# Two transformer layers: latent and differential attention, each with a gated FFN

A Trainium2 kernel in Tile, and a series of changes to it. Each change is traced through the code, then its result is given.

The kernel runs 1024 tokens through two layers: latent attention with rotary keys, then differential attention, each followed by an output projection, layer norm and a gated FFN built from split products. Most matmul operands are stored as a high and a low F32R tile, and PE accumulates their products in PSUM banks of tags `s`, `m`, `t` and `o`, which ACT and VectorE empty. `attention` walks over heads and 128-row blocks, scoring a few blocks ahead of `turn` (transposes) and `mix` (the value product), while `fill` places other work into numbered slots. Tile derives semaphores from the data accesses and hands out slots per tag; `behind` adds ordering edges that carry no data. DRAM tiles such as `o_dr` and `on_dr` hold head outputs between phases.

## The inputs

The reference program's inputs, by name, type and shape:

~~~text
x: float32 [1, 1024, 1024]
mla_w_in: float32 [1, 1024, 704]
mla_g_q: float32 [1, 384]
mla_g_kv: float32 [1, 256]
mla_w_uq: float32 [1, 384, 1536]
mla_w_ukv: float32 [1, 256, 2048]
mla_w_o: float32 [1, 1024, 1024]
diff_w_in: float32 [1, 1024, 3072]
diff_lam_q1: float32 [1, 64]
diff_lam_k1: float32 [1, 64]
diff_lam_q2: float32 [1, 64]
diff_lam_k2: float32 [1, 64]
diff_g_sub: float32 [1, 128]
diff_w_o: float32 [1, 1024, 1024]
ln_mix_g: float32 [2, 1024]
ln_mix_b: float32 [2, 1024]
ffn_w_gu: float32 [2, 1024, 5632]
ffn_w_down: float32 [2, 2816, 1024]
ln_ffn_g: float32 [2, 1024]
ln_ffn_b: float32 [2, 1024]
~~~

## The kernel

This version passes the check below. Parts that the changes do not touch are left out, as marked.

~~~python
import itertools
import math
from contextlib import ExitStack
import concourse.bass as bass
import concourse.tile as tile
from concourse import mybir
from concourse._compat import with_exitstack
F32 = mybir.dt.float32
F32R = mybir.dt.float32r
AF = mybir.ActivationFunctionType
ALU = mybir.AluOpType
PSUM = bass.MemoryType.PSUM
DRAM = bass.MemoryType.DRAM
P = 128
S = 1024
D = 1024
NTB = S // P
KD = D // P
H = 8
RQ = 384
RKV = 256
NQ = RQ // P
NKV = RKV // P
ROPE = 64
DFF = 2816
NFF = DFF // P
ALPHA = 4.0 ** 0.25
LN_EPS = 1e-5
RMS_EPS = 1e-6
MLA_SCALE = float(192.0 ** -0.5)
LAMBDA_INIT = 0.8 - 0.6 * math.exp(-0.3)
BIGF = 3.0e38
PS_BUFS = (4, 2, 2)
PS_BUFS_A = (2, 3, 3)
PS_BUFS_B = (3, 2, 2, 1)
LAST_ORDER = (6, 7, 4, 5, 2, 3, 0, 1)
# ... lines 37 to 69 left out
):
    nc = tc.nc
    V, A, G, T = nc.vector, nc.scalar, nc.gpsimd, nc.tensor
    cp = ctx.enter_context(tc.tile_pool(name="cp", bufs=1))
    sp = ctx.enter_context(tc.tile_pool(name="sp", bufs=8))
    ident = cp.tile([P, P], F32, tag="ident", name="ident")
    ones = cp.tile([P, P], F32, tag="ones", name="ones")
    cst = cp.tile([P, 48], F32, tag="cst", name="cst")
    edge = ctx.enter_context(tc.tile_pool(name="edge", bufs=1, side="right"))
    late = edge.tile([P, 504], F32, tag="edge", name="edge")
    wp = ctx.enter_context(tc.tile_pool(name="wp", bufs=3))
    big = ctx.enter_context(tc.tile_pool(name="big", bufs=5))
    apart = ctx.enter_context(tc.tile_pool(name="apart", bufs=1))
    ps, ps_bufs, ps_stack = None, None, None
    def banks(name, bufs):
        nonlocal ps, ps_bufs, ps_stack
        if ps_stack is not None:
            ps_stack.close()
        ps_stack, ps_bufs = ExitStack(), bufs
        ps = ps_stack.enter_context(tc.tile_pool(name=name, bufs=1, space=PSUM, reuse_waits="tile"))
    banks("ps0", PS_BUFS_A)
    dr = ctx.enter_context(tc.tile_pool(name="dr", bufs=1, space=DRAM))
# ... lines 92 to 96 left out
    def f32(t):
        return t.bitcast(F32)
    def big_tile(name, dt=F32R):
        return big.tile([P, 2, 1024], dt, tag="big", name=name)
    def ps_s(name):
        return ps.tile([P, 512], F32, tag="s", bufs=ps_bufs[0], name=name)
    def ps_m(name):
        return ps.tile([P, 512], F32, tag="m", bufs=ps_bufs[1], name=name)
    def ps_t(name):
        return ps.tile([P, 512], F32, tag="t", bufs=ps_bufs[2], name=name)
    def ps_o(name):
        return ps.tile([P, 512], F32, tag="o", bufs=ps_bufs[3], name=name) if len(ps_bufs) > 3 else ps_m(name)
    def spin(n, name):
        t = ps_s(name)
        for i in range(n):
            T.matmul(t[:, :P], ones, ones, start=True, stop=True)
    def small(name, n=1):
        return sp.tile([P, 2], F32, tag="small", name=name, bufs=22)[:, :n]
    newest = {}
    def load_w(src, cols, name, hi=None, lo=None, eng=None, raw=None, after=()):
        if raw is None:
            raw = wp.tile([P, 1024], F32, tag="wr", bufs=2, name=f"r_{name}")
        newest["weight load"] = nc.sync.dma_start(raw[:, :cols], src).ins
        if hi is None:
            hi = wp.tile([P, 1024], F32R, tag="wh", name=f"h_{name}")
            lo = wp.tile([P, 1024], F32R, tag="wl", name=f"l_{name}")
# ... lines 123 to 128 left out
    def load_pairs(src, name):
        raw = wp.tile([P, 1024], F32, tag="wr", bufs=2, name=f"r_{name}")
        nc.sync.dma_start(raw, src)
        rows = []
        for i, tag in enumerate(("wh", "wl")):
            t = wp.tile([P, 2, 2, 256], F32R, tag=tag, name=f"{tag[1]}_{name}")
# ... lines 135 to 138 left out
        return rows
    def mm3(ps_out, pairs):
        n = len(pairs)
        for i, (lh, ll, rh, rl) in enumerate(pairs):
            T.matmul(ps_out, lh, rh, start=(i == 0), stop=False)
            T.matmul(ps_out, lh, rl, start=False, stop=False)
            T.matmul(ps_out, ll, rh, start=False, stop=(i == n - 1))
    def tr(ps_out, in_):
        T.transpose(ps_out, in_, ident)
    def bcast_row(pool, src, n, name, tag, eng=None):
        t = pool.tile([P, n], F32, tag=tag, name=name, bufs=1)
        (eng or nc.gpsimd).dma_start(t, src.partition_broadcast(P))
        return t
    def behind(i, j):
        tc.add_manual_dep(
            i, j.name,
            mybir.DependencyInfo(mybir.DependencyClass.NoSync, mybir.DependencyReason.DATA),
            reason="kept in program order",
        )
    def layer_norm(z, sums, junk, y, g, b, name, dst):
        nmu = small(f"nmu_{name}", 2)
        V.tensor_scalar(nmu[:, 0:1], sums[:, 0:1], sums[:, 1:2], -1.0 / (32 * D), ALU.add, ALU.mult)
        V.tensor_scalar(nmu[:, 1:2], sums[:, 0:1], sums[:, 1:2], -1.0 / D, ALU.add, ALU.mult)
        ssq = small(f"ssq_{name}", 2)
        squares = [
            A.activation(
                junk[i], z[:, i * 512:(i + 1) * 512], AF.Square,
                bias=nmu[:, 0:1], scale=1.0 / 32, accum_out=ssq[:, i:i + 1],
            )
            for i in range(2)
        ]
        centred = V.scalar_tensor_tensor(y, z, nmu[:, 1:2], g, ALU.add, ALU.mult)
        ve = small(f"ve_{name}")
        V.tensor_scalar(ve, ssq[:, 0:1], ssq[:, 1:2], LN_EPS, ALU.add, ALU.add)
        rs = small(f"rs_{name}")
        G.tensor_tensor(rs, ve, mhalf[:, 0:1], ALU.pow)
        newest["normed"] = centred.ins, V.scalar_tensor_tensor(y, y, rs, b, ALU.mult, ALU.add).ins
        nc.sync.dma_start(dst, y)
        return squares[0].ins, centred.ins
    def to_xT(y, xT, tb, name, where):
        hf, c = tb // 4, (tb % 4) * P
        for kq in range(0, KD, 4):
# ... lines 181 to 188 left out
    def new_xT(pool, name):
        t = {
            (p, hf): pool.tile([P, KD, 512], F32R, tag=f"xT{p}{hf}", name=f"xT{p}{hf}_{name}")
            for hf in range(2) for p in range(2)
        }
        return [[t[p, hf] for hf in range(2)] for p in range(2)]
    def softmax_block(lp, q_pass, s_bias, i, scale, name):
# ... lines 196 to 198 left out
        l = lp.tile([P, 1024], F32, tag="l", name=f"l_{name}")
        mx = BIGF
        for b in range(nb):
            s = ps_s(f"s_{name}_{b}")
            ks = slice(b * w, (b + 1) * w)
            for j, (lh, rh) in enumerate(q_pass):
                T.matmul(s[:, :w], lh, rh[:, ks], start=(j == 0), stop=(j == len(q_pass) - 1))
            bv = s_bias[:, 896 - P * i + b * w:896 - P * i + (b + 1) * w]
            m = small(f"mx_{name}_{b}")
            V.tensor_tensor_reduce(l[:, ks], s[:, :w], bv, -scale, mx, ALU.add, ALU.min, m)
            mx = m
        sm = small(f"sm_{name}")
        newest["exp"] = A.activation(l[:, :n], l[:, :n], AF.Exp, bias=mx, scale=-1.0, accum_out=sm).ins
        r = small(f"r_{name}")
        V.reciprocal(r, sm)
        return l, r
    def transpose_block(ptp, pts, l, i, name):
        qc = (i % 2) * P
        for jq in range(i // 4 + 1):
            nj = min(4, i + 1 - 4 * jq)
            pt = ps_t(f"pt_{name}_{jq}")
            for jj in range(nj):
                j = 4 * jq + jj
                tr(pt[:, jj * P:(jj + 1) * P], l[:, j * P:(j + 1) * P])
            for jp in range(2 * jq, 2 * jq + (nj + 1) // 2):
                n = min(2, i + 1 - 2 * jp)
                if i % 2 == 0:
                    pts[jp] = ptp.tile([P, 2, 2, 256], F32R, tag="pt", name=f"pt_{name}_{jp}")
                src = pt[:, (jp % 2) * 256:(jp % 2) * 256 + n * P].rearrange("p (j q) -> p j q", j=n)
                hv, lv = (pts[jp][:, a, :n, qc:qc + P] for a in range(2))
                newest["hi"] = A.copy(hv, src).ins
                newest["lo"] = V.tensor_tensor(lv, src, f32(hv), ALU.subtract).ins
                for key in ("hi", "lo"):
                    if ("first", key) in newest:
                        behind(newest[key], newest.pop(("first", key)))
    def pv_group(pts, g, v_of, name):
        po = ps_o(f"o_{name}").rearrange("p (a q) -> p a q", a=2)
        nj = 2 * g + 2
        for j in range(nj):
            pt = pts[j // 2][:, :, j % 2]
            vh, vl = v_of(j)
            c = slice(P, 256) if j == nj - 1 else slice(0, 256)
            T.matmul(po[:, :, c], vh, pt[:, :, c], start=(j == 0), stop=False, skip_group_check=True)
            T.matmul(po[:, 0, c], vl, pt[:, 0, c], start=False, stop=(j == nj - 1), skip_group_check=True)
        return po
    def attention(score, turn, mix, fill, la, hp):
        blocks = [(h, i) for h in range(H - 1) for i in range(NTB)] + [(H - 1, i) for i in LAST_ORDER]
        for fn in fill.get(-1, ()):
            fn()
        for b in range(la):
            score(*blocks[b])
        for b, (h, i) in enumerate(blocks):
            if b and i % 2 == 0:
                mix(blocks[b - 1][0], blocks[b - 1][1] // 2)
            if b + la < len(blocks):
                with tc.high_priority(hp[0]):
                    score(*blocks[b + la])
            with tc.high_priority(hp[1]):
                turn(h, i)
            for fn in fill.get(b, ()):
                fn()
        mix(blocks[-1][0], blocks[-1][1] // 2)
    class FirstBlock:
        HEADS = 6
        def __init__(self, w_o, o_dram):
            self.w_o, self.o_dram, self.tb = w_o, o_dram, LAST_ORDER[0]
            self.wo, self.m = [], {}
        def weight(self, h, after=(), pool=None):
# ... lines 267 to 270 left out
            elif h == 6:
                t = pool.tile([P, 2, D], F32R, tag=f"wo{h}", name=f"wo0_{h}", bufs=1)
                dst = (t[:, 0], t[:, 1])
            self.wo.append(load_w(self.w_o[h], 1024, f"wo0_{h}", *dst, after=after))
        def source(self, tb, hs=slice(0, H)):
            return self.o_dram[tb // 2][hs, :, (tb % 2) * P:(tb % 2) * P + P].rearrange("h p q -> p h q")
        def load(self, hs):
            if hs.start == 0:
                self.of = apart.tile([P, H - 1, P], F32, tag="of", name="of_first")
                t = apart.tile([P, 2, D], F32R, tag="oh", name="oh_first")
                self.ot = t.rearrange("p a (h q) -> p a h q", h=H)
            nc.sync.dma_start(self.of[:, hs], self.source(self.tb, hs))
        def split(self, hs, o=None):
            o = self.of[:, hs] if o is None else o().rearrange("p (h q) -> p h q", h=1)
            oh, ol = self.ot[:, 0, hs], self.ot[:, 1, hs]
            i = A.copy(oh, o).ins
            j = V.tensor_tensor(ol, o, f32(oh), ALU.subtract).ins
            for k, key in ((i, "hi"), (j, "lo")):
                behind(k, newest[key])
                newest["first", key] = k
        def begin(self, nh, h0, h1):
            if h0 == 0:
                self.m[nh] = (ps_m, ps_t)[nh](f"zp_first_{nh}")
            product(self.m[nh], self.ot, self.wo, nh, h0, h1)
    def product(m, ot, wo, nh, h0, h1, after=None):
        c = slice(nh * 512, nh * 512 + 512)
        for h in range(h0, h1):
# ... lines 298 to 305 left out
    def out_proj(side, first, x_src, x_dst, lng, lnb, xo):
        with tc.tile_pool(name="op0", bufs=2, side=side, reuse_waits="tile") as pool:
# ... lines 308 to 312 left out
            for tb in LAST_ORDER:
                nm = f"a0_{tb}"
                ot = first.ot
                if prev is not None:
                    of = pool.tile([P, H, P], F32, tag="of", name=f"of_{nm}", bufs=2)
                    loaded = nc.sync.dma_start(of, first.source(tb)).ins
                    ot = pool.tile([P, 2, D], F32R, tag="oh", name=f"oh_{nm}").rearrange("p a (h q) -> p a h q", h=H)
# ... lines 320 to 325 left out
                zy = pool.tile([P, 2, D], F32, tag="zy", name=f"zy_{nm}")
# ... lines 327 to 349 left out
    class OutProj:
        HEADS = H - 2
        def __init__(self, side, w_dr, o_dram, o_here, x_src, x_dst, scale):
            self.st = ExitStack()
            self.pool = self.st.enter_context(tc.tile_pool(name="op1", bufs=2, side=side, reuse_waits="tile"))
            self.o_dram, self.o_here, self.x_src, self.x_dst, self.scale = o_dram, o_here, x_src, x_dst, scale
            self.oh, self.z, self.sums, self.m = {}, {}, {}, {}
            def pooled(tag, name):
                return self.pool.tile([P, 2, D], F32R, tag=tag, name=name, bufs=1)
            def wo_load(h):
# ... lines 360 to 362 left out
                else:
                    wo[h] = [wp.tile([P, D], F32R, tag=f"w{p}", name=f"w{p}o1_{h}") for p in "hl"]
# ... lines 365 to 371 left out
            self.gb = self.pool.tile([P, 2, D], F32, tag="gb", name="gb1", bufs=1)
# ... lines 373 to 386 left out
        def of(self, tb):
            nm = f"a1_{tb}"
            first = tb in LAST_ORDER[:2]
            if tb == LAST_ORDER[0]:
                hl = [wp.tile([P, D], F32R, tag=f"w{p}", name=f"o{p}_{nm}") for p in "hl"]
            elif first:
                hl = [self.oh_b[:, p] for p in range(2)]
            elif LAST_ORDER.index(tb) % 2:
                t = self.pool.tile([P, 2, D], F32R, tag="oh", name=f"oh_{nm}", bufs=1)
# ... lines 396 to 403 left out
        def z_load(self, tb):
            nm = f"a1_{tb}"
            if tb in LAST_ORDER[:2]:
                z = wp.tile([P, D], F32, tag="wr", name=f"z_{nm}", bufs=2)
# ... lines 408 to 413 left out
        def split(self, tb, hs, o):
            oh, ol = (t[:, hs] for t in self.oh[tb])
            A.activation(oh, o, AF.Copy, scale=self.scale)
            V.scalar_tensor_tensor(ol, o, self.scale, f32(oh), ALU.mult, ALU.subtract)
        def product(self, tb, nh, heads, stop):
            if (tb, nh) not in self.m:
                where = ps_t if (nh and tb not in LAST_ORDER[:2]) or (tb, heads[0]) == (LAST_ORDER[1], self.HEADS) else ps_m
                self.m[tb, nh] = where(f"zp_a1_{tb}_{nh}_{heads[0]}")
            m, c = self.m[tb, nh], slice(nh * 512, nh * 512 + 512)
            oh, ol = self.oh[tb]
            start = heads[0] in (0, self.HEADS) and not (heads[0] and tb not in LAST_ORDER[:2])
            for h in heads:
                for a, w in ((oh, 0), (oh, 1), (ol, 0)):
                    T.matmul(
                        m, a[:, h, :], self.wo[h][w][:, c], start=(start and h == heads[0] and a is oh and w == 0),
                        stop=(stop and h == heads[-1] and a is ol), skip_group_check=True,
                    )
        def added(self, tb, nh, scale, last):
            z, c = self.z[tb][0], slice(nh * 512, nh * 512 + 512)
            kw = {"accum_out": self.sums[tb][:, nh:nh + 1]} if last else {}
            V.scalar_tensor_tensor(z[:, c], z[:, c], scale, self.m[tb, nh], ALU.mult, ALU.add, **kw)
        def early(self, tb, heads):
            for nh in range(2):
                self.product(tb, nh, heads, heads[-1] == self.HEADS - 1)
            if heads[-1] == self.HEADS - 1:
                for nh in range(2):
                    self.added(tb, nh, ALPHA, False)
                    del self.m[tb, nh]
        def late(self, tb):
            self.split(tb, slice(self.HEADS, H), self.o_here(tb))
            first = tb in LAST_ORDER[:2]
            for nh in range(2):
                self.product(tb, nh, range(self.HEADS if first else 0, H), True)
                self.added(tb, nh, 1.0 if first else ALPHA, True)
# ... lines 448 to 482 left out
    def new_x(pools, name):
        xo = {}
        for kh in range(2):
            xo[kh, 0] = [
                pools[0].tile([P, 4, 512], F32R, tag=f"x{p}{kh}", name=f"x{p}{kh}_{name}", bufs=1) for p in "hl"
            ]
        for tag, pool, keys in (("ra", pools[1], ((1, 0), (1, 1))), ("rb", pools[2], ((0, 0), (0, 1)))):
            for kh, th in keys:
                xo["r", kh, th] = pool.tile([P, 4, 512], F32, tag=tag, name=f"xr{kh}{th}_{name}", bufs=2)
        return xo
    def split(dst, src, eng):
        hi, lo = dst
        return A.copy(hi, src).ins, eng.tensor_tensor(lo, src, f32(hi), ALU.subtract).ins
    turns = {"op": 0}
    def op_unit(src, eng, name, tags=("wh", "wl"), pool=None):
        tag = tags[turns["op"] % len(tags)]
        turns["op"] += 1
        where = wp if tag in ("wh", "wl") else pool
        t = where.tile([P, 2, 512], F32R, tag=tag, name=f"op_{name}", bufs=6 if pool is where else 3)
        newest["op"] = split((t[:, 0], t[:, 1]), src, eng)
        return t
    def swap(side):
        return "left" if side == "right" else "right"
    def ffn(side, xo, xst, pending, layer, x_src, x_dst, lng, lnb, next_x):
        nm = f"f{layer}"
        h_dr = [dr.tile([7, P, 4, 512], F32, name=f"h_dr{layer}_{g}") for g in range(3)]
        xst[2].close()
        st = ExitStack()
        pool = st.enter_context(tc.tile_pool(name=f"ff{layer}", bufs=1, side=side, reuse_waits="tile"))
        pool4 = st.enter_context(tc.tile_pool(name=f"ft{layer}", bufs=1, side=swap(side), reuse_waits="tile"))
# ... lines 513 to 516 left out
        pg_dr = dr.tile([npre // 2, P, 4, 512], F32, name=f"pg_dr{layer}")
        def p1g0(n):
            t, i = (tmp[n], 2) if n in tmp and n > 1 else (pg[n // 2], 2 * (n % 2))
            return t[:, i], t[:, i + 1]
# ... lines 521 to 528 left out
        def load(n):
            if n in r or n >= NFF:
                return
            r[n] = big_tile(f"gr{layer}_{n}", F32).rearrange("p a (b c) -> p (a b) c", b=2)
            i = nc.sync.dma_start(r[n], w_gu[layer, order[n]]).ins
            if n == npre - 1:
                behind(i, newest["tmp"])
        def load_pre(n, eng):
            if n % 2 == 0:
                pg[n // 2] = big_tile(f"pg{layer}_{n}", F32).rearrange("p a (b c) -> p (a b) c", b=2)
            t = wp.tile([P, 2, 512], F32, tag="wr", name=f"gp{layer}_{n}", bufs=2)
# ... lines 540 to 549 left out
        def prepare(n, pr):
# ... lines 551 to 569 left out
            if pr == "7":
                s3 = wp.tile([P, 2, 512], F32, tag="wr", name=f"s3_{layer}_{n}", bufs=2)[:, 0]
# ... lines 572 to 637 left out
        def new_tmp(n):
            if n == NFF - 1:
                tmp[n] = big_tile(f"tmp{layer}_{n}", F32).rearrange("p a (b c) -> p (a b) c", b=2)
                return
            tmp[n] = pool_a.tile([P, 4, 512], F32, tag="ra", name=f"tmp{layer}_{n}", bufs=2)
            if 1 < n < npre:
                newest["tmp"] = nc.sync.dma_start(tmp[n][:, 2:4], pg_dr[n // 2][:, 2 * (n % 2):2 * (n % 2) + 2]).ins
# ... lines 645 to 679 left out
        def gates(n):
            for pr in "12":
                for i in (n, n + 1):
                    consume(i, pr)
            if n:
                nc.sync.dma_start(pg_dr[n // 2], pg[n // 2])
# ... lines 686 to 698 left out
        for key, where in (("t2", pool), ("t1", pool), ("b22", pool), ("t3", pool), ("t4", pool4)):
            xs[key] = [
                where.tile([P, 4, 512], F32R, tag=f"{key}{p}", name=f"{key}{p}_{nm}") for p in "hl"
            ]
        def part(key, k, src, eng, after=()):
            done = split([t[:, k] for t in xs[key]], src[:, k], eng)
            newest["cast", key] = done[0]
            for i, j in zip(done, after):
                behind(i, j)
# ... lines 708 to 715 left out
        ahead = 4
        def second(key, dst, a, b, eng, after=()):
            for k in range(4):
                i = V.tensor_tensor(dst[:, k], a[:, k], b[:, k], ALU.subtract).ins
                for _, j in after:
                    behind(i, j)
                part(key, k, dst, eng, after[-1] if after else ())
# ... lines 723 to 750 left out
        pool = st.enter_context(tc.tile_pool(name=f"fd{layer}", bufs=1, side=side, reuse_waits="tile"))
        stx = ExitStack()
        poolh = stx.enter_context(tc.tile_pool(name=f"fh{layer}", bufs=2, side=swap(side), reuse_waits="tile"))
        poolx = stx.enter_context(tc.tile_pool(name=f"fx{layer}", bufs=1, side=swap(side), reuse_waits="tile"))
# ... lines 755 to 758 left out
        tt = {
            j: poolx.tile([P, 2, 512], F32, tag=f"tt{j}", name=f"tt{layer}_{j}")
# ... lines 761 to 763 left out
        def load_down(dst, src):
            i = nc.sync.dma_start(dst, src).ins
            if in_order:
                behind(i, chain[-1])
            chain.append(i)
        def from_h(s, name, tags=tags):
            for gi, (j0, j1) in enumerate(groups):
                r = poolh.tile([P, 4, 512], F32, tag="rawh", name=f"rh{layer}_{name}_{gi}")
# ... lines 772 to 793 left out
        def unit(src, name, eng=G, tags=tags):
            return op_unit(src, eng, f"w{layer}_{name}", tags, pool)
        def b11():
            for j in range(11):
                load_down(tt[j], w_dn[layer, j].rearrange("p (b c) -> p b c", b=2))
                yield unit(tt[j][:, 0], f"b11_{j}", V if j < early else G)
        def t1():
            for j in range(11):
                i = V.tensor_tensor(tt[j][:, 0], tt[j][:, 1], tt[j][:, 0], ALU.subtract).ins
                behind(i, h_lows[min(j + 4, max(10, j + 6))])
                yield unit(tt[j][:, 0], f"t1_{j}")
        def t2():
            for j, r in enumerate(w_block(1, hi_half, "t2")):
                low = newest["op"][1]
                for i in range(2):
                    behind(V.tensor_tensor(tt[j][:, i], r, tt[j][:, i], ALU.subtract).ins, low)
                yield unit(tt[j][:, 0], f"t2_{j}")
        def t3():
            for j in range(11):
                yield unit(tt[j][:, 1], f"t3_{j}")
        def block(kh, cs, name):
            for j, r in enumerate(w_block(kh, cs, name)):
                yield unit(r, f"{name}_{j}")
        def t4():
            for j, r in enumerate(w_block(1, lo_half, "t4")):
# ... lines 819 to 828 left out
                t = poolx.tile([P, 2, 512], F32R, tag=f"tt{j}", name=f"wt4{layer}_{j}")
# ... lines 830 to 853 left out
        def rows(half, tb):
            return tb + 4 - 4 * half
        def added(half, cs, o, tb, acc=None, scale=1.0):
            n = rows(half, tb)
            banks_read.append(V.scalar_tensor_tensor(
                z[n][:, cs], z[n][:, cs], scale, o, ALU.mult, ALU.add,
                **({} if acc is None else {"accum_out": sums[n][:, acc:acc + 1]}),
            ).ins)
        def finish(tb, junk, y=None):
            y = z[tb] if y is None else y
            return layer_norm(z[tb], sums[tb], junk, y, g, b, f"{nm}_{tb}", x_dst[tb * P:(tb + 1) * P, :])
        def accumulators(name, tag):
            if tag == "x":
                return [ps_s(f"d{name}{layer}_{t}") for t in range(4)]
            return [(ps_m if t < 2 else ps_t)(f"d{name}{layer}_{t}") for t in range(4)]
        early = 3
        for tb in range(4):
            z[tb] = pool.tile([P, D], F32, tag="zd", name=f"z{layer}_{tb}", bufs=4)
# ... lines 872 to 881 left out
        for tb in range(4, 8):
            z[tb] = pool.tile([P, D], F32, tag="zu", name=f"z{layer}_{tb}", bufs=4)
# ... lines 884 to 921 left out
        if next_x is None:
# ... lines 923 to 934 left out
            def on_v(i):
                if order:
                    behind(i.ins, order[-1])
                order.append(i.ins)
# ... lines 939 to 978 left out
            def centred(t, k=None):
                c = slice(0, D) if k is None else (lo_half, hi_half)[k]
                on_v(V.scalar_tensor_tensor(y[t][:, c], z[t][:, c], nmu[t], g[:, c], ALU.add, ALU.mult))
            def scale(t):
                e = between[t][:, 1:2]
                ve = small(f"ve_{nm}_{t}")
                on_v(V.tensor_scalar(ve, ssq[t][:, 0:1], e, LN_EPS, ALU.add, ALU.add))
                G.tensor_tensor(rs[t], ve, mhalf[:, 0:1], ALU.pow)
            def done(t, cuts=(0, D)):
                for c in map(slice, cuts, cuts[1:]):
                    on_v(V.scalar_tensor_tensor(y[t][:, c], y[t][:, c], rs[t], b[:, c], ALU.mult, ALU.add))
                    nc.sync.dma_start(x_dst[t * P:(t + 1) * P, c], y[t][:, c])
# ... lines 991 to 1007 left out
        else:
# ... lines 1009 to 1019 left out
            junk = wp.tile([P, 2, 512], F32, tag="wr", name=f"junk_{nm}", bufs=2)
# ... lines 1021 to 1041 left out
    o_dr = [dr.tile([H, P, 256], F32, name=f"o_dr_{g}") for g in range(4)]
    on_dr = dr.tile([H - 2, P, 2, S], F32, name="on_dr")
    zero_dr = dr.tile([P, 512], F32, name="zero_dr")
    wo_dr = [dr.tile([P, 2, D], F32, name=f"wo_dr{h}") for h in range(H)]
    xs_dr = [dr.tile([S, D], F32, name=f"xs_dr{l}") for l in range(3)]
    lat4 = [[big_tile(f"c{p}{hf}").rearrange("p a (b t) -> p (a b) t", b=2) for hf in range(2)] for p in range(2)]
    ast = ExitStack()
    krp = ast.enter_context(tc.tile_pool(name="krp", bufs=1))
    lat2 = [big_tile("ck_hi"), krp.tile([P, 2, S], F32R, tag="cklo", name="ck_lo")]
    kr1, kr2 = lat2[0][:, 1], lat2[1][:, 1]
    ba, cos, sin = (krp.tile([P, S], F32, tag=t, name=t) for t in ("ba", "cos", "sin"))
    def lat(p, k, t0, n):
        if k < 4:
            return lat4[p][t0 // 512][:, k, t0 % 512:t0 % 512 + n]
        return lat2[p][:, 0, t0:t0 + n]
    with tc.tile_pool(name="a0", bufs=2, side="right") as pool:
        xs, win = {}, []
        def load_x(tb, i=0, n=1, queue=nc.sync, cast=None):
            if tb not in xs:
                xs[tb] = (
                    pool.tile([P, D], F32R, tag="xh", name=f"xh{tb}", bufs=3),
                    pool.tile([P, D], F32R, tag="xl", name=f"xl{tb}", bufs=3),
                    pool.tile([P, D], F32, tag="x", name=f"x_{tb}", bufs=3),
# ... lines 1065 to 1070 left out
        def load_w_in(k):
            hi = pool.tile([P, 704], F32R, tag=f"wih{k}", name=f"wih{k}", bufs=1)
            lo = pool.tile([P, 704], F32R, tag=f"wil{k}", name=f"wil{k}", bufs=1)
            raw = pool.tile([P, 704], F32, tag="wraw", name=f"wraw{k}", bufs=5)
# ... lines 1075 to 1095 left out
        kt = pool.tile([P, NTB, P], F32, tag="kt", name="kt", bufs=1)
        nc.sync.dma_start(kt, c_krope)
        def project(tbs):
            ms = [(ps_m(f"hq{tb}"), ps_t(f"hk{tb}")) for tb in tbs]
            for k in range(KD):
                kc = slice(k * P, (k + 1) * P)
                wh, wl = win[k]
                for tb, (hq, hk) in zip(tbs, ms):
# ... lines 1104 to 1107 left out
                    for lh, w, st, sp_ in three:
                        T.matmul(hq[:, :384], lh[:, kc], w[:, 0:384], start=st, stop=sp_)
                        T.matmul(hk[:, :320], lh[:, kc], w[:, 384:704], start=st, stop=sp_)
            return ms
        def latents(tb, hq, hk):
            junk = pool.tile([P, 384], F32, tag="junk", name=f"junk{tb}")
            ssq = small(f"ssq{tb}", 2)
            A.activation(junk, hq[:, :384], AF.Square, accum_out=ssq[:, 0:1])
            A.activation(junk[:, :256], hk[:, :256], AF.Square, accum_out=ssq[:, 1:2])
            ve = small(f"cve{tb}", 2)
            V.tensor_scalar(ve[:, 0:1], ssq[:, 0:1], 1.0 / RQ, RMS_EPS, ALU.mult, ALU.add)
# ... lines 1119 to 1121 left out
            cn = pool.tile([P, 768], F32, tag="cn", name=f"cn{tb}")
            ra = pool.tile([P, 64], F32, tag="ra", name=f"ra{tb}")
            rb = pool.tile([P, 64], F32, tag="rb", name=f"rb{tb}")
            V.tensor_tensor(ra, hk[:, 256:320], kt[:, tb, 0:64], ALU.mult)
            V.tensor_tensor(rb[:, 0:32], hk[:, 288:320], kt[:, tb, 64:96], ALU.mult)
            V.tensor_tensor(rb[:, 32:64], hk[:, 256:288], kt[:, tb, 96:128], ALU.mult)
            V.tensor_tensor(cn[:, 640:704], ra, rb, ALU.add)
            V.tensor_tensor(cn[:, 704:768], ra, rb, ALU.add)
            V.scalar_tensor_tensor(cn[:, :384], hq[:, :384], rs[:, 0:1], gq, ALU.mult, ALU.mult)
            V.scalar_tensor_tensor(cn[:, 384:640], hk[:, :256], rs[:, 1:2], gk, ALU.mult, ALU.mult)
            return cn
        def turn_c(tb, cn):
            hf, c, tcs = tb // 4, slice((tb % 4) * P, (tb % 4) * P + P), slice(tb * P, tb * P + P)
            for k0, nk, dst in ((0, 4, [t[hf][:, :, c] for t in lat4]), (4, 2, [t[:, :, tcs] for t in lat2])):
                pc = ps_s(f"cp{tb}_{k0}")
                for k in range(nk):
                    tr(pc[:, k * P:(k + 1) * P], cn[:, (k0 + k) * P:(k0 + k + 1) * P])
                src = pc[:, :nk * P].rearrange("p (k t) -> p k t", k=nk)
                A.copy(dst[0], src)
# ... lines 1141 to 1159 left out
    def load_late():
        nc.sync.dma_start(gs, g_sub)
        for t, src in zip(lv, (lam_q1, lam_k1, lam_q2, lam_k2)):
            nc.sync.dma_start(t, src.partition_broadcast(P))
# ... lines 1164 to 1171 left out
    with ast as st:
        pool = st.enter_context(tc.tile_pool(name="a1", bufs=2, reuse_waits="tile"))
        vp = st.enter_context(tc.tile_pool(name="a1v", bufs=12, side="right", reuse_waits="tile"))
        lp = st.enter_context(tc.tile_pool(name="a1l", bufs=4, side="right", reuse_waits="tile"))
        ptp = st.enter_context(tc.tile_pool(name="a1p", bufs=5, side="right", reuse_waits="tile"))
        vt, qr, qn, kn, wts, lt, pts, obs, roped = {}, {}, {}, {}, {}, {}, {}, {}, {}
        def q_rope(pr, hf):
# ... lines 1179 to 1186 left out
            ra = pool.tile([P, 512], F32, tag="qra", name=f"qra{pr}_{hf}", bufs=1)
            rb = pool.tile([P, 512], F32, tag="qrb", name=f"qrb{pr}_{hf}", bufs=1)
# ... lines 1189 to 1192 left out
            for k in range(2):
                qr[2 * pr + k, hf] = pool.tile([P, 512], F32R, tag=f"qr{k}", name=f"qr{k}_{pr}_{hf}", bufs=3)
# ... lines 1195 to 1206 left out
        def values(pr, tb):
# ... lines 1208 to 1214 left out
            vh = vp.tile([P, 256], F32R, tag="vh", name=f"vh{pr}_{tb}")
            vl = vp.tile([P, 256], F32R, tag="vl", name=f"vl{pr}_{tb}")
# ... lines 1217 to 1219 left out
        def q_nope(h, hf):
# ... lines 1221 to 1227 left out
            qh = pool.tile([P, 512], F32R, tag="qh", name=f"qh{h}_{hf}", bufs=3)
            ql = pool.tile([P, 512], F32R, tag="ql", name=f"ql{h}_{hf}", bufs=3)
# ... lines 1230 to 1232 left out
        def k_nope(h, hf):
            wh, wl = wts["h", h]
            if hf == 0:
                kn[h] = tuple(pool.tile([P, S], F32R, tag=f"kn{p}", name=f"kn{p}_{h}") for p in range(2))
# ... lines 1237 to 1244 left out
        def split_wo(h):
            for p, t in enumerate(load_w(w_o_b[h], 1024, f"pwo{h}")):
                nc.sync.dma_start(wo_dr[h][:, p], f32(t))
# ... lines 1248 to 1258 left out
        def turn_a(h, i):
            transpose_block(ptp, pts.setdefault((h, i // 2), {}), lt.pop((h, i)), i, f"a{h}_{i}")
        def mix_a(h, g):
            hc = slice((h % 2) * P, (h % 2) * P + P)
            po = pv_group(pts.pop((h, g)), g, lambda j: tuple(v[:, hc] for v in vt[h // 2, j]), f"a{h}_{g}")
            ob = obs[g] = vp.tile([P, 256], F32, tag="ob", name=f"ob{h}_{g}", bufs=2)
            V.tensor_reduce(ob, po.rearrange("p a q -> p q a"), mybir.AxisListType.X, ALU.add)
            nc.sync.dma_start(o_dr[g][h], ob)
        fill = {}
        def at(slot, fn, *args):
            fill.setdefault(slot, []).append(lambda: fn(*args))
# ... lines 1270 to 1294 left out
        def store_zeros():
            t = wp.tile([P, 1024], F32R, tag="wl", name="zeros")
            A.copy(t[:, :512], ba[:, :512])
            nc.sync.dma_start(zero_dr, f32(t[:, :512]))
# ... lines 1299 to 1312 left out
    def x_pools(name, side):
        stacks = [ExitStack() for _ in range(3)]
        pools = [
            x.enter_context(tc.tile_pool(name=f"{n}{name}", bufs=1, side=side, reuse_waits="tile"))
            for x, n in zip(stacks, ("xo", "xa", "xb"))
        ]
        return new_x(pools, name), stacks + [pools[1]]
    xst, wts = ExitStack(), {}
    def next_x(after=()):
# ... lines 1322 to 1326 left out
        pool = xst.enter_context(tc.tile_pool(name="xp0", bufs=1, side="right", reuse_waits="tile"))
# ... lines 1328 to 1334 left out
    with ExitStack() as st:
        lp = st.enter_context(tc.tile_pool(name="b1l", bufs=5, reuse_waits="tile"))
        pool = st.enter_context(tc.tile_pool(name="b1", bufs=2, reuse_waits="tile"))
        ptp = st.enter_context(tc.tile_pool(name="b1p", bufs=4, reuse_waits="tile"))
        bb = pool.tile([P, S], F32, tag="bb", name="bb", bufs=1)
# ... lines 1340 to 1345 left out
        q_lo = [qt[1][:, 1]] + [pool.tile([P, S], F32R, tag=f"ql{j}", name=f"ql{j}", bufs=1) for j in range(2)]
        for ql in q_lo:
            for mp in range(2):
                b = slice(64 - mp * 64, 128 - mp * 64)
                nc.sync.dma_start(f32(ql[b, mp * 512:mp * 512 + 512]), zero_dr[b])
        def values_b(pr, tb):
            if ("v", pr) not in wts:
# ... lines 1353 to 1356 left out
            hf, c = tb // 4, slice((tb % 4) * P, (tb % 4) * P + P)
            m = ps_m(f"bv{pr}_{tb}")
            m = m.rearrange("p (a c) -> p a c", a=2)
            for k in range(KD):
                T.matmul(m, xT[0][hf][:, k, c], w[k], start=(k == 0), stop=False, skip_group_check=True)
                T.matmul(m[:, 0], xT[1][hf][:, k, c], w[k][:, 0], start=False, stop=(k == KD - 1),
                         skip_group_check=True)
            vh = pool.tile([P, 256], F32R, tag="vh", name=f"bvh{pr}_{tb}", bufs=10)
            vl = pool.tile([P, 256], F32R, tag="vl", name=f"bvl{pr}_{tb}", bufs=10)
            t = late[:, :256]
            i = V.tensor_reduce(t, m.rearrange("p a c -> p c a"), mybir.AxisListType.X, ALU.add)
            A.copy(vh, t)
            G.tensor_tensor(vl, t, f32(vh), ALU.subtract)
            vt[pr, tb] = (vh, vl)
            return i.ins
        def proj_b(h, which, hf):
# ... lines 1373 to 1380 left out
            if which == 0:
                j = 2 * h + (hf if h < H - 1 else 1 - hf)
                q2, ql = q_slot[h, hf] = q_hi[j % 3], q_lo[j % 3]
                for mp in range(2):
                    a = slice(mp * 64, mp * 64 + 64)
                    b = slice(64 - mp * 64, 128 - mp * 64)
                    qh = q2[:, mp * 512:mp * 512 + 512]
                    A.activation(qh[a], m[a, :], AF.Copy, scale=sc)
                    V.scalar_tensor_tensor(
                        ql[a, mp * 512:mp * 512 + 512], m[a, :], sc, f32(qh[a]), ALU.mult, ALU.subtract
                    )
                    nc.gpsimd.dma_start(qh[b], qh[a])
            else:
                for mp in range(2):
                    a = slice(mp * 64, mp * 64 + 64)
                    b = slice(64 - mp * 64, 128 - mp * 64)
                    k = kt[h % 2][:, mp]
                    A.copy(k[a, hs], m[a, :])
                    V.tensor_tensor(k[b, hs], m[a, :], f32(k[a, hs]), ALU.subtract)
        def score_b(h, i):
            c = slice((i % 4) * P, (i % 4) * P + P)
            n = (i + 1) * P
            (q2, ql), k = q_slot[h, i // 4], kt[h % 2]
            (l0, r0), (l1, r1) = [
                softmax_block(
                    lp,
                    [(t[:, m * 512:m * 512 + 512][:, c], k[:, m]) for t in (q2, ql)],
                    bb, i, float(2.0 ** -(h + 1)), f"b{h}_{i}_{m}",
                )
                for m in range(2)
            ]
            G.tensor_scalar(l1[:, :n], l1[:, :n], r1, nlam, ALU.mult, ALU.mult)
            V.scalar_tensor_tensor(l0[:, :n], l0[:, :n], r0, l1[:, :n], ALU.mult, ALU.add)
            lt[h, i] = l0
        def turn_b(h, i):
            transpose_block(ptp, pts.setdefault((h, i // 2), {}), lt.pop((h, i)), i, f"b{h}_{i}")
        def mix_b(h, g):
            hc = slice((h % 2) * P, (h % 2) * P + P)
            po = pv_group(pts.pop((h, g)), g, lambda j: tuple(v[:, hc] for v in vt[h // 2, j]), f"b{h}_{g}")
            V.tensor_reduce(o_rows(h, g), po.rearrange("p a q -> p q a"), mybir.AxisListType.X, ALU.add)
        def o_rows(h, g, n=1):
            return ob[:, h % 2, g * 256:(g + n) * 256]
        def last_rows(tb):
            return ob[:, :, tb * P:(tb + 1) * P]
        def norm_b(h, g0=0, g1=4):
            t = lp.tile([P, S], F32, tag="l", name=f"sq{h}_{g0}")
            sqs[h, g0] = [(t[:, (g - g0) * 256:min(g + 2, g1) * 256 - g0 * 256],
                           o_rows(h, g, min(2, g1 - g))) for g in range(g0, g1, 2)]
            for sq, o in sqs[h, g0]:
                A.activation(sq, o, AF.Square)
# ... lines 1431 to 1441 left out
        def store_b(h):
            t = apart.tile([P, 2, S], F32R, tag="oh", name=f"on{h}")
# ... lines 1444 to 1450 left out
        def at(slot, fn, *args):
            fill.setdefault(slot, []).append(lambda: fn(*args))
        def table():
            tc.keep_in_program_order(A.add_instruction(mybir.InstLoadActFuncSet(
                name=nc.get_next_instruction_name(), act_func_set_id=6, engine=mybir.EngineType.Activation)))
        def first_values():
            for tb in range(4, 8):
                out_of_banks = values_b(0, tb)
                if tb < 7:
                    for i in normed[tb - 3]:
                        behind(i, out_of_banks)
# ... lines 1462 to 1490 left out
        def begin_out():
            xst.close()
            proj.append(OutProj("right", wo_dr, on_dr, last_rows, xs_dr[1], xs_dr[2], gs))
        b = 8 * (H - 1) - 2
        at(b - 1, begin_out)
        for slot, what, args in (
            (2, "early", (first, (0, 1))), (3, "early", (first, (2, 3))), (4, "early", (first, (4, 5))),
            (6, "early", (second, (0, 1, 2))), (7, "early", (second, (3, 4, 5))),
            (8, "late", (first,)),
        ):
# ... lines 1501 to 1509 left out
def kernel(**inputs):
    import numpy as np
    import concourse.bacc as bacc
    from concourse.bass_utils import run_bass_kernel_spmd
    a = {k: np.asarray(v) for k, v in inputs.items()}
    f = np.float32
    def cc(v):
        return np.ascontiguousarray(v)
    w_uq = a["mla_w_uq"][0].reshape(NQ, P, H, 192)
    w_ukv = a["mla_w_ukv"][0].reshape(NKV, P, H, 256)
    w_a1 = np.concatenate(
        [
            w_uq[..., :128].transpose(2, 1, 0, 3).reshape(H, P, NQ * P),
            w_ukv[..., :128].transpose(2, 1, 0, 3).reshape(H, P, NKV * P),
        ],
        axis=2,
    )
    rope = w_uq[..., 128:].reshape(NQ, P, H // 2, 128).transpose(2, 1, 0, 3).reshape(H // 2, P, NQ * P)
    uv = w_ukv[..., 128:].reshape(NKV, P, H // 2, 256).transpose(2, 1, 0, 3).reshape(H // 2, P, NKV * 256)
    w_a2 = np.concatenate([rope, uv], axis=2)
    wd = a["diff_w_in"][0].reshape(KD, P, 3, H, 128)
    w_b_qk = cc(wd[:, :, :2].transpose(3, 2, 1, 0, 4)).reshape(H, 2, P, KD * P)
    w_b_v = (
        wd[:, :, 2].reshape(2, 4, P, H // 2, 256).transpose(3, 0, 2, 1, 4).reshape(H // 2, 2, P, 1024)
    )
    gu = a["ffn_w_gu"].reshape(2, 2, 4, P, 2, NFF, P)
    w_gu = gu.transpose(0, 5, 3, 4, 1, 2, 6).reshape(2, NFF, P, 4, 512)
    inv = (f(10000.0) ** (-np.arange(0, ROPE, 2, dtype=f) / f(ROPE))).astype(f)
    ang = np.arange(S, dtype=f)[:, None] * inv[None, :]
    cos, sin = np.cos(ang).astype(f), np.sin(ang).astype(f)
    c_cos = np.concatenate([cos.T] * 4, axis=0)
    c_sin = np.concatenate([sin.T, -sin.T] * 2, axis=0)
    c_krope = np.concatenate([cos, cos, -sin, sin], axis=1).reshape(NTB, P, P).transpose(1, 0, 2)
    p = np.arange(P)[:, None]
    c = np.arange(S)[None, :]
    masked = (p < 64) & (c >= 960)
    c_bias_a = np.where(masked, f(-1e30), f(0.0)).astype(f)
    c_bias_b = np.where(masked, f(-1e30), -np.abs(896 + p - c).astype(f)).astype(f)
    arrays = {
        "x": a["x"].reshape(S, D),
        "xt": cc(a["x"].reshape(NTB, P, KD, P).transpose(0, 3, 2, 1)).reshape(NTB, P, D),
        "w_in_a": a["mla_w_in"].reshape(KD, P, 704),
        "w_a1": w_a1,
        "w_a2": w_a2,
        "g_q": a["mla_g_q"].reshape(RQ),
        "g_kv": a["mla_g_kv"].reshape(RKV),
        "w_o_a": a["mla_w_o"].reshape(H, P, D),
        "w_b_qk": w_b_qk,
        "w_b_v": w_b_v,
        "lam_q1": a["diff_lam_q1"].reshape(64),
        "lam_k1": a["diff_lam_k1"].reshape(64),
        "lam_q2": a["diff_lam_q2"].reshape(64),
        "lam_k2": a["diff_lam_k2"].reshape(64),
        "g_sub": a["diff_g_sub"].reshape(P, 1),
        "w_o_b": a["diff_w_o"].reshape(H, P, D),
        "ln_mix_g": a["ln_mix_g"],
        "ln_mix_b": a["ln_mix_b"],
# ... lines 1567 to 1579 left out
    for name, v in arrays.items():
        v = cc(v)
        dram[f"in_{name}"] = v
        args.append(nc.dram_tensor(f"in_{name}", v.shape, mybir.dt.from_np(v.dtype), kind="ExternalInput").ap())
    args.append(nc.dram_tensor("out_0_dram", (S, D), F32, kind="ExternalOutput").ap())
# ... lines 1585 to 1589 left out
~~~

## The check

Each version is built for the chip and then run in the instruction-level simulator with its race detector on. The run must end, and the outputs must be finite and agree with the reference within bounds. A version can fail by a data race (a PSUM bank conflict among them), a semaphore race, a deadlock, NaN or inf, wrong values, a read of memory that it has not written, or a refusal by the build. The simulator fills memory that was never written with NaN and refuses most reads of bytes that still belong to an earlier tile. Tile gives a tile its slot at its first write; tiles of one tag take their slots in the order in which the code first writes them, while other ready work may be reordered; a deadlock over slots is found when the kernel is built.

## Change 1, to the kernel above

~~~diff
--- before.py
+++ after.py
@@ -144,7 +144,7 @@
             T.matmul(ps_out, lh, rl, start=False, stop=False)
             T.matmul(ps_out, ll, rh, start=False, stop=(i == n - 1))
     def tr(ps_out, in_):
-        T.transpose(ps_out, in_, ident)
+        return T.transpose(ps_out, in_, ident).ins
     def bcast_row(pool, src, n, name, tag, eng=None):
         t = pool.tile([P, n], F32, tag=tag, name=name, bufs=1)
         (eng or nc.gpsimd).dma_start(t, src.partition_broadcast(P))
@@ -155,6 +155,20 @@
             mybir.DependencyInfo(mybir.DependencyClass.NoSync, mybir.DependencyReason.DATA),
             reason="kept in program order",
         )
+    marks, kept = {}, (
+        ('turn b6_7 0', 'out 6 0 1'),
+        ('score b7_4_1 1 0', 'out 6 1 3'),
+        ('score b7_5_0 0 0', 'score b7_4_1 1 1'),
+        ('score b7_5_0 0 0', 'out 6 0 4'),
+        ('turn b7_7 0', 'out 6 1 4'),
+        ('mix b7_3 0', 'out 6 1 5'),
+    )
+    def mark(key, i):
+        marks[key] = i
+        for a, b in kept:
+            if key in (a, b) and a in marks and b in marks:
+                behind(marks[a], marks[b])
+        return i
     def layer_norm(z, sums, junk, y, g, b, name, dst):
         nmu = small(f"nmu_{name}", 2)
         V.tensor_scalar(nmu[:, 0:1], sums[:, 0:1], sums[:, 1:2], -1.0 / (32 * D), ALU.add, ALU.mult)
@@ -202,7 +216,8 @@
             s = ps_s(f"s_{name}_{b}")
             ks = slice(b * w, (b + 1) * w)
             for j, (lh, rh) in enumerate(q_pass):
-                T.matmul(s[:, :w], lh, rh[:, ks], start=(j == 0), stop=(j == len(q_pass) - 1))
+                one = T.matmul(s[:, :w], lh, rh[:, ks], start=(j == 0), stop=(j == len(q_pass) - 1))
+                mark(f"score {name} {b} {j}", one.ins)
             bv = s_bias[:, 896 - P * i + b * w:896 - P * i + (b + 1) * w]
             m = small(f"mx_{name}_{b}")
             V.tensor_tensor_reduce(l[:, ks], s[:, :w], bv, -scale, mx, ALU.add, ALU.min, m)
@@ -219,7 +234,7 @@
             pt = ps_t(f"pt_{name}_{jq}")
             for jj in range(nj):
                 j = 4 * jq + jj
-                tr(pt[:, jj * P:(jj + 1) * P], l[:, j * P:(j + 1) * P])
+                mark(f"turn {name} {j}", tr(pt[:, jj * P:(jj + 1) * P], l[:, j * P:(j + 1) * P]))
             for jp in range(2 * jq, 2 * jq + (nj + 1) // 2):
                 n = min(2, i + 1 - 2 * jp)
                 if i % 2 == 0:
@@ -238,7 +253,8 @@
             pt = pts[j // 2][:, :, j % 2]
             vh, vl = v_of(j)
             c = slice(P, 256) if j == nj - 1 else slice(0, 256)
-            T.matmul(po[:, :, c], vh, pt[:, :, c], start=(j == 0), stop=False, skip_group_check=True)
+            i = T.matmul(po[:, :, c], vh, pt[:, :, c], start=(j == 0), stop=False, skip_group_check=True)
+            mark(f"mix {name} {j}", i.ins)
             T.matmul(po[:, 0, c], vl, pt[:, 0, c], start=False, stop=(j == nj - 1), skip_group_check=True)
         return po
     def attention(score, turn, mix, fill, la, hp):
@@ -424,10 +440,11 @@
             start = heads[0] in (0, self.HEADS) and not (heads[0] and tb not in LAST_ORDER[:2])
             for h in heads:
                 for a, w in ((oh, 0), (oh, 1), (ol, 0)):
-                    T.matmul(
+                    i = T.matmul(
                         m, a[:, h, :], self.wo[h][w][:, c], start=(start and h == heads[0] and a is oh and w == 0),
                         stop=(stop and h == heads[-1] and a is ol), skip_group_check=True,
                     )
+                mark(f"out {tb} {nh} {h}", i.ins)
         def added(self, tb, nh, scale, last):
             z, c = self.z[tb][0], slice(nh * 512, nh * 512 + 512)
             kw = {"accum_out": self.sums[tb][:, nh:nh + 1]} if last else {}
@@ -1494,7 +1511,7 @@
         b = 8 * (H - 1) - 2
         at(b - 1, begin_out)
         for slot, what, args in (
-            (2, "early", (first, (0, 1))), (3, "early", (first, (2, 3))), (4, "early", (first, (4, 5))),
+            (1, "early", (first, (0, 1))), (1, "early", (first, (2, 3))), (2, "early", (first, (4, 5))),
             (6, "early", (second, (0, 1, 2))), (7, "early", (second, (3, 4, 5))),
             (8, "late", (first,)),
         ):
@@ -1524,7 +1541,10 @@
         ],
         axis=2,
     )
-    rope = w_uq[..., 128:].reshape(NQ, P, H // 2, 128).transpose(2, 1, 0, 3).reshape(H // 2, P, NQ * P)
+    mixed = np.arange(64).reshape(2, 32).T.reshape(64)
+    w_in = a["mla_w_in"].reshape(KD, P, 704)
+    w_in = cc(np.concatenate([w_in[..., :640], w_in[..., 640:][..., mixed]], axis=2))
+    rope = cc(w_uq[..., 128:][..., mixed]).reshape(NQ, P, H // 2, 128).transpose(2, 1, 0, 3).reshape(H // 2, P, NQ * P)
     uv = w_ukv[..., 128:].reshape(NKV, P, H // 2, 256).transpose(2, 1, 0, 3).reshape(H // 2, P, NKV * 256)
     w_a2 = np.concatenate([rope, uv], axis=2)
     wd = a["diff_w_in"][0].reshape(KD, P, 3, H, 128)
@@ -1537,9 +1557,9 @@
     inv = (f(10000.0) ** (-np.arange(0, ROPE, 2, dtype=f) / f(ROPE))).astype(f)
     ang = np.arange(S, dtype=f)[:, None] * inv[None, :]
     cos, sin = np.cos(ang).astype(f), np.sin(ang).astype(f)
-    c_cos = np.concatenate([cos.T] * 4, axis=0)
-    c_sin = np.concatenate([sin.T, -sin.T] * 2, axis=0)
-    c_krope = np.concatenate([cos, cos, -sin, sin], axis=1).reshape(NTB, P, P).transpose(1, 0, 2)
+    c_cos = np.concatenate([np.repeat(cos.T, 2, axis=0)] * 2, axis=0)
+    c_sin = np.concatenate([np.stack([sin.T, -sin.T], axis=1).reshape(64, S)] * 2, axis=0)
+    c_krope = np.concatenate([np.repeat(cos, 2, axis=1), -sin, sin], axis=1).reshape(NTB, P, P).transpose(1, 0, 2)
     p = np.arange(P)[:, None]
     c = np.arange(S)[None, :]
     masked = (p < 64) & (c >= 960)
@@ -1548,7 +1568,7 @@
     arrays = {
         "x": a["x"].reshape(S, D),
         "xt": cc(a["x"].reshape(NTB, P, KD, P).transpose(0, 3, 2, 1)).reshape(NTB, P, D),
-        "w_in_a": a["mla_w_in"].reshape(KD, P, 704),
+        "w_in_a": w_in,
         "w_a1": w_a1,
         "w_a2": w_a2,
         "g_q": a["mla_g_q"].reshape(RQ),
~~~

The change adds a `kept` table of PE ordering edges, moves three early `OutProj` calls to earlier slots, and interleaves the rope columns of `w_in`, `rope` and their cosine and sine tables. Two things are to be checked: whether `latents` and `q_rope` multiply each interleaved rope column's partner by the matching sine, and whether the `kept` edges form no cycle with data and slot order.

`mixed` is 0, 32, 1, 33 and so on, so rope column 2j of `w_in` holds old column j and column 2j+1 holds old column 32+j. `project` writes `w[:, 384:704]` into `hk[:, :320]`, so `hk[:, 256:320]` carries that order and rotary partners are neighbours. `latents` is untouched: `V.tensor_tensor(rb[:, 0:32], hk[:, 288:320], kt[:, tb, 64:96], ALU.mult)` still pairs column c with column c+32. Column 0 needs old column 32, now `hk` column 257, but takes `hk` column 288, which is old column 16. `ra` matches `np.repeat(cos, 2, axis=1)`; `rb` does not. Both key copies, `cn[:, 640:704]` and `cn[:, 704:768]`, are rotated with wrong partners.

In `kept`, `behind(marks[a], marks[b])` holds a transpose, score or mix matmul of head 6 or 7 behind an `out 6` matmul of heads 0 to 5, or behind a score of an earlier block. Those products use no head 6 or 7 result and take `m` banks, while the held matmuls take `t`, `s` and `o`; block 5 is scored after block 4 in the code as well. So the edges close no circle. The build orders its work, and the first layer's scores are computed from wrong keys.

Verdict: it gives wrong values.

Result: the version gave wrong values.

~~~text
output 0 (1, 1024, 1024): relative error 5.549e-01 (under 2e-2 is asked for); farthest at (0, 932, 694): 1.9124072790145874 for -1.9326694011688232
~~~

## Change 2, to the kernel above

~~~diff
--- before.py
+++ after.py
@@ -1119,12 +1119,15 @@
             V.tensor_scalar(ve[:, 1:2], ssq[:, 1:2], 1.0 / RKV, RMS_EPS, ALU.mult, ALU.add)
             rs = small(f"crs{tb}", 2)
             G.tensor_tensor(rs, ve, mhalf, ALU.pow)
-            cn = pool.tile([P, 768], F32, tag="cn", name=f"cn{tb}")
+            if tb < NTB - 1:
+                cn = pool.tile([P, 768], F32, tag="cn", name=f"cn{tb}")
+            else:
+                cn = apart.tile([P, H - 1, P], F32, tag="of", name=f"cn{tb}").rearrange("p h q -> p (h q)")
             ra = pool.tile([P, 64], F32, tag="ra", name=f"ra{tb}")
             rb = pool.tile([P, 64], F32, tag="rb", name=f"rb{tb}")
             V.tensor_tensor(ra, hk[:, 256:320], kt[:, tb, 0:64], ALU.mult)
-            V.tensor_tensor(rb[:, 0:32], hk[:, 288:320], kt[:, tb, 64:96], ALU.mult)
-            V.tensor_tensor(rb[:, 32:64], hk[:, 256:288], kt[:, tb, 96:128], ALU.mult)
+            for i in range(2):
+                V.tensor_tensor(rb[:, i::2], hk[:, 257 - i:320:2], kt[:, tb, 64 + 32 * i:96 + 32 * i], ALU.mult)
             V.tensor_tensor(cn[:, 640:704], ra, rb, ALU.add)
             V.tensor_tensor(cn[:, 704:768], ra, rb, ALU.add)
             V.scalar_tensor_tensor(cn[:, :384], hq[:, :384], rs[:, 0:1], gq, ALU.mult, ALU.mult)
~~~

The change puts the last block's `cn` into the `of` tag of `apart`, and computes `rb` from alternate columns instead of halves. Two things are to be checked: whether the stride-2 slices of `rb` and `hk` pair the rope columns in the order that `w_in_a` and `c_krope` give them, and whether the one `of` slot passes from `cn` to `of_first` only after every `turn_c` read.

`"w_in_a": a["mla_w_in"].reshape(KD, P, 704)` keeps the rope columns in halves, and `c_krope` is `[cos, cos, -sin, sin]`, also by halves. Rope column c below 32 therefore needs column c+32 times `-sin` of frequency c. The new line with `i = 0` writes `rb[:, 0::2]` from `hk[:, 257:320:2]`: 32 columns on each side, so the shapes agree. Yet `rb` column 0 gets rope column 1 where column 32 is due, and `rb` column 2 gets rope column 3 times `-sin` of frequency 1 where column 34 and frequency 2 are due. `ra` still follows the halves, so `ra` plus `rb` is no rotation, for all eight blocks.

The last `cn` has 7 × 128 = 896 columns; its four writes cover 0 to 767, and `turn_c` reads six pieces of 128, all written. Tag `of` has one slot. `of_first` is first written by the DMA in `load`, and the slot is released only after every access to `cn`; no `turn_c` read needs `of_first`. That place holds, while `cn[:, 640:768]` carries wrong rotary keys into the scores of the first layer.

Verdict: it gives wrong values.

Result: the version gave wrong values.

~~~text
output 0 (1, 1024, 1024): relative error 4.840e-01 (under 2e-2 is asked for); farthest at (0, 874, 669): -1.104533076286316 for 2.194730281829834
~~~

## Change 3, to the kernel above

This one passes the check and is taken as given; later changes start from it.

~~~diff
--- before.py
+++ after.py
@@ -144,7 +144,7 @@
             T.matmul(ps_out, lh, rl, start=False, stop=False)
             T.matmul(ps_out, ll, rh, start=False, stop=(i == n - 1))
     def tr(ps_out, in_):
-        T.transpose(ps_out, in_, ident)
+        return T.transpose(ps_out, in_, ident).ins
     def bcast_row(pool, src, n, name, tag, eng=None):
         t = pool.tile([P, n], F32, tag=tag, name=name, bufs=1)
         (eng or nc.gpsimd).dma_start(t, src.partition_broadcast(P))
@@ -155,6 +155,20 @@
             mybir.DependencyInfo(mybir.DependencyClass.NoSync, mybir.DependencyReason.DATA),
             reason="kept in program order",
         )
+    marks, kept = {}, (
+        ('turn b6_7 0', 'out 6 0 1'),
+        ('score b7_4_1 1 0', 'out 6 1 3'),
+        ('score b7_5_0 0 0', 'score b7_4_1 1 1'),
+        ('score b7_5_0 0 0', 'out 6 0 4'),
+        ('turn b7_7 0', 'out 6 1 4'),
+        ('mix b7_3 0', 'out 6 1 5'),
+    )
+    def mark(key, i):
+        marks[key] = i
+        for a, b in kept:
+            if key in (a, b) and a in marks and b in marks:
+                behind(marks[a], marks[b])
+        return i
     def layer_norm(z, sums, junk, y, g, b, name, dst):
         nmu = small(f"nmu_{name}", 2)
         V.tensor_scalar(nmu[:, 0:1], sums[:, 0:1], sums[:, 1:2], -1.0 / (32 * D), ALU.add, ALU.mult)
@@ -202,7 +216,8 @@
             s = ps_s(f"s_{name}_{b}")
             ks = slice(b * w, (b + 1) * w)
             for j, (lh, rh) in enumerate(q_pass):
-                T.matmul(s[:, :w], lh, rh[:, ks], start=(j == 0), stop=(j == len(q_pass) - 1))
+                one = T.matmul(s[:, :w], lh, rh[:, ks], start=(j == 0), stop=(j == len(q_pass) - 1))
+                mark(f"score {name} {b} {j}", one.ins)
             bv = s_bias[:, 896 - P * i + b * w:896 - P * i + (b + 1) * w]
             m = small(f"mx_{name}_{b}")
             V.tensor_tensor_reduce(l[:, ks], s[:, :w], bv, -scale, mx, ALU.add, ALU.min, m)
@@ -219,7 +234,7 @@
             pt = ps_t(f"pt_{name}_{jq}")
             for jj in range(nj):
                 j = 4 * jq + jj
-                tr(pt[:, jj * P:(jj + 1) * P], l[:, j * P:(j + 1) * P])
+                mark(f"turn {name} {j}", tr(pt[:, jj * P:(jj + 1) * P], l[:, j * P:(j + 1) * P]))
             for jp in range(2 * jq, 2 * jq + (nj + 1) // 2):
                 n = min(2, i + 1 - 2 * jp)
                 if i % 2 == 0:
@@ -238,7 +253,8 @@
             pt = pts[j // 2][:, :, j % 2]
             vh, vl = v_of(j)
             c = slice(P, 256) if j == nj - 1 else slice(0, 256)
-            T.matmul(po[:, :, c], vh, pt[:, :, c], start=(j == 0), stop=False, skip_group_check=True)
+            i = T.matmul(po[:, :, c], vh, pt[:, :, c], start=(j == 0), stop=False, skip_group_check=True)
+            mark(f"mix {name} {j}", i.ins)
             T.matmul(po[:, 0, c], vl, pt[:, 0, c], start=False, stop=(j == nj - 1), skip_group_check=True)
         return po
     def attention(score, turn, mix, fill, la, hp):
@@ -424,10 +440,11 @@
             start = heads[0] in (0, self.HEADS) and not (heads[0] and tb not in LAST_ORDER[:2])
             for h in heads:
                 for a, w in ((oh, 0), (oh, 1), (ol, 0)):
-                    T.matmul(
+                    i = T.matmul(
                         m, a[:, h, :], self.wo[h][w][:, c], start=(start and h == heads[0] and a is oh and w == 0),
                         stop=(stop and h == heads[-1] and a is ol), skip_group_check=True,
                     )
+                mark(f"out {tb} {nh} {h}", i.ins)
         def added(self, tb, nh, scale, last):
             z, c = self.z[tb][0], slice(nh * 512, nh * 512 + 512)
             kw = {"accum_out": self.sums[tb][:, nh:nh + 1]} if last else {}
@@ -1494,7 +1511,7 @@
         b = 8 * (H - 1) - 2
         at(b - 1, begin_out)
         for slot, what, args in (
-            (2, "early", (first, (0, 1))), (3, "early", (first, (2, 3))), (4, "early", (first, (4, 5))),
+            (1, "early", (first, (0, 1))), (1, "early", (first, (2, 3))), (2, "early", (first, (4, 5))),
             (6, "early", (second, (0, 1, 2))), (7, "early", (second, (3, 4, 5))),
             (8, "late", (first,)),
         ):
~~~

## Change 4, on top of change 3

~~~diff
--- before.py
+++ after.py
@@ -216,8 +216,7 @@
             s = ps_s(f"s_{name}_{b}")
             ks = slice(b * w, (b + 1) * w)
             for j, (lh, rh) in enumerate(q_pass):
-                one = T.matmul(s[:, :w], lh, rh[:, ks], start=(j == 0), stop=(j == len(q_pass) - 1))
-                mark(f"score {name} {b} {j}", one.ins)
+                T.matmul(s[:, :w], lh, rh[:, ks], start=(j == 0), stop=(j == len(q_pass) - 1))
             bv = s_bias[:, 896 - P * i + b * w:896 - P * i + (b + 1) * w]
             m = small(f"mx_{name}_{b}")
             V.tensor_tensor_reduce(l[:, ks], s[:, :w], bv, -scale, mx, ALU.add, ALU.min, m)
@@ -234,7 +233,7 @@
             pt = ps_t(f"pt_{name}_{jq}")
             for jj in range(nj):
                 j = 4 * jq + jj
-                mark(f"turn {name} {j}", tr(pt[:, jj * P:(jj + 1) * P], l[:, j * P:(j + 1) * P]))
+                tr(pt[:, jj * P:(jj + 1) * P], l[:, j * P:(j + 1) * P])
             for jp in range(2 * jq, 2 * jq + (nj + 1) // 2):
                 n = min(2, i + 1 - 2 * jp)
                 if i % 2 == 0:
~~~

The change drops the `mark` calls on score matmuls and transposes, so only the `kept` pair of `mix b7_3 0` and `out 6 1 5` can take effect. Two things are to be checked: whether slots of tags `m`, `s` and `t` can all be granted without the five other edges, and whether the remaining edge agrees with data and slot order.

`mark` adds an edge only when `a in marks and b in marks`. Five `kept` pairs contain a `turn` or `score` key, which nothing records now, so five edges vanish; they were NoSync edges and carried no data. First writes within one tag follow the code, so `m`, `s` and `t` hand out slots in one fixed sequence whatever the schedule: an instruction that runs sooner cannot take another tile's turn. Dropping edges therefore only removes ordering constraints from the version it starts from. The releases need none of them: an `s` tile is freed by its `V.tensor_tensor_reduce`, a `pt` tile by `A.copy` and the subtract, and the two `m` tiles of block 6 by `added` after head 5.

The pair left is `('mix b7_3 0', 'out 6 1 5')`: head 7's first mix matmul goes behind a product of head 5. `early` multiplies only heads 0 to 5 into its `m` bank, and `on_dr` has `H - 2` = 6 heads, so that product reads nothing of head 7. The mix writes a tile from `ps_o`, opened after the two `m` tiles, so the edge runs with data and slot order.

Verdict: it passes the check.

Result: the version passed the check.
